# A change to a kernel

A Trainium2 kernel in Tile. Each change is traced through the code before it is run; then its result is given, and at the end why.

## The inputs

From the reference program:

~~~python
D_MODEL = 1024
BATCH = 1
SEQ = 512
DEPTH = 2
HEAD_DIM = 64
ROPE_THETA = 10000.0
RMS_EPS = 1e-6
NEG_INF = -1e30
FORCE_SCORE = 1e9
BAND_BLK = 128
DIL_GROUPS = ((128, 1), (512, 4), (2048, 16))
A_GROUPS = len(DIL_GROUPS)
A_HEADS = 4
A_WIDTH = A_GROUPS * A_HEADS * HEAD_DIM
A_OUT = A_HEADS * HEAD_DIM
NSA_HEADS = 8
NSA_KV = 2
NSA_REP = NSA_HEADS // NSA_KV
NSA_Q_WIDTH = NSA_HEADS * HEAD_DIM
NSA_KV_WIDTH = NSA_KV * HEAD_DIM
NSA_BRANCHES = 3
CMP_LEN = 32
CMP_STRIDE = 16
CMP_HID = 256
SEL_LEN = 64
SEL_TOPK = 16
SEL_QBLK = 64
WIN_LEN = 512
D_FF = 2816
CONV_W = 3
N_MOD = 6
IN_SIZES = (A_WIDTH, A_WIDTH, A_WIDTH, NSA_Q_WIDTH,
            NSA_KV_WIDTH, NSA_KV_WIDTH, NSA_KV_WIDTH, NSA_KV_WIDTH, NSA_KV_WIDTH, NSA_KV_WIDTH,
            NSA_HEADS * NSA_BRANCHES, D_MODEL, D_MODEL)
N_IN = sum(IN_SIZES)
kernel_name = 'hybrid_dilated_nsa_convffn_adaln_block'
_drawn_inputs = setup_inputs
def setup_inputs(seed: int = 0) -> dict:
    key = jax.random.key(seed)
    ks = jax.random.split(key, 24)
    f32 = jnp.float32
    D = D_MODEL
    def nrm(k, shape, std):
        return jax.random.normal(k, shape, f32) * std
    return {
        'x': nrm(ks[0], (BATCH, SEQ, D), 1.0),
        'c': nrm(ks[1], (BATCH, D), 1.0),
        'norm1_g': 1.0 + nrm(ks[2], (DEPTH, D), 0.02),
        'norm2_g': 1.0 + nrm(ks[3], (DEPTH, D), 0.02),
        'final_g': 1.0 + nrm(ks[4], (D,), 0.02),
        'w_mod': nrm(ks[5], (DEPTH, D, N_MOD * D), 0.5 * D ** -0.5),
        'b_mod': nrm(ks[6], (DEPTH, N_MOD * D), 0.01),
        'w_in': nrm(ks[7], (DEPTH, D, N_IN), D ** -0.5),
        'cmp_pe_k': nrm(ks[8], (DEPTH, CMP_LEN, HEAD_DIM), 0.1),
        'cmp_pe_v': nrm(ks[9], (DEPTH, CMP_LEN, HEAD_DIM), 0.1),
        'cmp_w1_k': nrm(ks[10], (DEPTH, CMP_LEN * HEAD_DIM, CMP_HID), (CMP_LEN * HEAD_DIM) ** -0.5),
        'cmp_w2_k': nrm(ks[11], (DEPTH, CMP_HID, HEAD_DIM), CMP_HID ** -0.5),
        'cmp_w1_v': nrm(ks[12], (DEPTH, CMP_LEN * HEAD_DIM, CMP_HID), (CMP_LEN * HEAD_DIM) ** -0.5),
        'cmp_w2_v': nrm(ks[13], (DEPTH, CMP_HID, HEAD_DIM), CMP_HID ** -0.5),
        'w_br_a': nrm(ks[14], (DEPTH, A_OUT, D), A_OUT ** -0.5),
        'w_br_b': nrm(ks[15], (DEPTH, NSA_Q_WIDTH, D), NSA_Q_WIDTH ** -0.5),
        'w_out': nrm(ks[16], (DEPTH, D, D), D ** -0.5),
        'w_up': nrm(ks[17], (DEPTH, D, 2 * D_FF), D ** -0.5),
        'conv_w': nrm(ks[18], (DEPTH, CONV_W, 2 * D_FF), 0.5),
        'conv_b': nrm(ks[19], (DEPTH, 2 * D_FF), 0.01),
        'w_down': nrm(ks[20], (DEPTH, D_FF, D), D_FF ** -0.5),
    }
def setup_inputs(seed=0):
    import zlib
    import numpy as np
    out = dict(_drawn_inputs(seed))
    spreads = {}
    factors = {'norm1_g': 8.0,
     'norm2_g': 8.0,
     'final_g': 2.875,
     'b_mod': 6.003,
     'cmp_pe_k': 8.0,
     'cmp_pe_v': 7.875,
     'cmp_w1_k': 4.229,
     'cmp_w2_k': 4.299,
     'conv_b': 8.0}
    for name, (base, spread) in spreads.items():
        noise = np.random.default_rng([zlib.crc32(name.encode()), seed]).standard_normal(out[name].shape)
        drawn = base * np.exp(spread * noise) if base else spread * noise
        out[name] = jnp.asarray(drawn.astype(out[name].dtype))
    for name, factor in factors.items():
        out[name] = (out[name] * factor).astype(out[name].dtype)
    return out
~~~

## The kernel

This version passes the check below. Parts that the changes do not touch are left out, as marked.

~~~python
from contextlib import ExitStack, contextmanager
import numpy as np
import concourse.bass as bass
import concourse.tile as tile
from concourse import mybir
from concourse._compat import with_exitstack
F32 = mybir.dt.float32
F32R = mybir.dt.float32r
AF = mybir.ActivationFunctionType
ALU = mybir.AluOpType
AX = mybir.AxisListType
P = 128
S = 512
D = 1024
NB = S // P
KD = D // P
DEPTH = 2
HD = 64
DFF = 2816
NF = DFF // P
NU = 2 * NF
NCMP = 31
NEG = -1e30
EPS = 1e-6
C_TRI = 0
C_G0 = C_TRI + 512
C_G2 = C_G0 + 256
C_CM = C_G2 + P
C_VAL = C_CM + 4 * 32
C_COSN = C_VAL + 4
C_SINN = C_COSN + 256
C_COSP = C_SINN + 256
C_SINP = C_COSP + 256
C_END = C_SINP + 256
def shape_constants():
    t = np.zeros((P, C_END), np.float32)
    q = np.arange(P)[:, None]
    k = np.arange(P)[None, :]
    tri = np.where(k <= q, 0.0, NEG)
    t[:, C_TRI + 384:C_TRI + 512] = tri
    t[:, C_G0:C_G0 + P] = np.where(k >= q, 0.0, NEG)
    t[:, C_G0 + P:C_G0 + 2 * P] = tri
    t[:, C_G2:C_G2 + P] = np.where((k <= q) & ((q - k) % 4 == 0), 0.0, NEG)
    n = np.arange(32)
    for b in range(NB):
        tok = b * P + np.arange(P)
        ok = (16 * n[None, :] + 31 <= tok[:, None]) & (n[None, :] < NCMP)
        t[:, C_CM + 32 * b:C_CM + 32 * b + 32] = np.where(ok, 0.0, NEG)
        t[:, C_VAL + b] = ok.any(1)
    inv = (np.float32(1.0) / (np.float32(10000.0) ** (np.arange(0, HD, 2, dtype=np.float32) / np.float32(HD)))).astype(np.float32)
    ang = np.arange(S, dtype=np.float32)[:, None] * inv[None, :]
    cos, sin = np.cos(ang).astype(np.float32), np.sin(ang).astype(np.float32)
    cos2 = np.concatenate([cos, cos], 1)
    sin2 = np.concatenate([-sin, sin], 1)
    for src, nat, per in ((cos2, C_COSN, C_COSP), (sin2, C_SINN, C_SINP)):
        t[:, nat:nat + 256] = src.reshape(NB, P, HD).transpose(1, 0, 2).reshape(P, 256)
        t[:, per:per + 256] = src.reshape(P, NB, HD).reshape(P, 256)
    idn = np.concatenate([np.eye(P), np.ones((P, P))], 1).astype(np.float32)
    return {"consts": t, "idn": idn}
def together(*gens):
    gens = list(gens)
    while gens:
        for g in list(gens):
            if next(g, gens) is gens:
                gens.remove(g)
class Trunk:
    KEEP = dict(st=3, wh=2, wl=2, h=16, tmp=3)
    SLOTS = {
        "Y": dict(o=8, dq=12),
        "AT": dict(a=18, v=4, p=8, pt=4, dk=6, cst=1, kch=1, kcl=1, z32=1, sig=1, sall=2, sw=2, sz=1, stN=1, stP=1,
                   s16=4, hid=1, hidT=1, zv=1, w2=1, vc=1, den=8, nm=8),
        "ME": dict(yy=22, m=16, gate=2),
        "FF": dict(act=44, gate=2, wr=16),
        "ST": dict(macc=4, ms=16),
    }
    WIDE = ("wr", "ms", "macc")
    PBUFS = dict(mm=4, at=4)
    def __init__(self, ctx, tc, io, dbg=None):
        self.tc, self.nc, self.io, self.dbg = tc, tc.nc, io, dbg or {}
        self.keep = ctx.enter_context(tc.tile_pool(name="keep", bufs=1, side="right"))
        self.ps = ctx.enter_context(tc.tile_pool(name="ps", bufs=1, space=bass.MemoryType.PSUM))
        self.dr = ctx.enter_context(tc.tile_pool(name="dr", bufs=1, space=bass.MemoryType.DRAM))
        self.tags = {}
        self.n = 0
    @contextmanager
    def scope(self, name):
        with self.tc.tile_pool(name=name, bufs=1, side="left", reuse_waits="tile") as pool:
            old = dict(self.tags)
            for tag, n in self.SLOTS[name].items():
                self.tags[tag] = (pool, n // 2 if tag in self.WIDE else n)
            yield
            self.tags = old
    def t(self, tag, shape, dt=F32, bufs=None):
        self.n += 1
        pool, n = self.tags.get(tag, (self.keep, bufs or self.KEEP.get(tag)))
        return pool.tile(shape, dt, tag=tag, name=f"{tag}_{self.n}", bufs=n)
    def pt(self, tag, shape=None):
        self.n += 1
        return self.ps.tile(shape or [P, 512], F32, tag=tag, name=f"p{tag}_{self.n}", bufs=self.PBUFS[tag])
    def dump(self, name, ap):
        if name in self.dbg:
            self.nc.sync.dma_start(self.dbg[name], ap)
    def load_x(self, b, half):
        self.x[b, half] = self.t("h", [P, 512])
        self.nc.sync.dma_start(self.x[b, half], self.xd[b * P:(b + 1) * P, half * 512:half * 512 + 512])
    def setup(self):
        nc, io = self.nc, self.io
# ... lines 108 to 119 left out
        for b in range(NB):
            for half in range(2):
                self.load_x(b, half)
        p0 = self.pt("at")
        nc.tensor.transpose(p0[:, 0:KD], crow, self.ident[0:KD, 0:KD])
        cc = self.t("cc", [P, KD], bufs=1)
# ... lines 126 to 129 left out
        nc.vector.scalar_tensor_tensor(th, th, 1.0, cc, op0=ALU.add, op1=ALU.mult)
        nc.vector.tensor_scalar(self.sc, th, 0.5, None, op0=ALU.mult)
        self.nhalf = self.t("nhalf", [P, 1], bufs=1)
        nc.vector.memset(self.nhalf, -0.5)
        p1 = self.pt("at")
        nc.tensor.transpose(p1[:, 0:P], rows[:, 0, :], self.ident)
        vc = self.t("veccol", [P, P], bufs=1)
        nc.vector.tensor_copy(vc, p1[:, 0:P])
        self.bmc = lambda l, g, k, n: vc[:, l * 48 + g * KD + k:l * 48 + g * KD + k + n]
        self.ngc = lambda l, which, k, n: vc[:, 96 + 16 * which + 8 * l + k:96 + 16 * which + 8 * l + k + n]
    def setup_late(self):
        nc, io = self.nc, self.io
        rows = self.t("st", [P, 5, P])
        off = {}
        for i, name in enumerate(("cmp_pe_k", "cmp_pe_v")):
            o = off[name] = 32 * i
            nc.sync.dma_start(rows[o:o + 32, 0, :], io[name].rearrange("l (a b) d -> (l a) (b d)", b=2))
            half = io[name].rearrange("l (a b) d -> (l a) b d", b=2)
            nc.sync.dma_start(rows[o:o + 32, 1, 0:64], half[:, 1, :])
            nc.sync.dma_start(rows[o:o + 32, 1, 64:128], half[:, 0, :])
        cw = io["conv_w"].rearrange("l w (k p) -> (l w k) p", p=P)
        cb = io["conv_b"].rearrange("l (k p) -> (l k) p", p=P)
# ... lines 152 to 155 left out
        cols = self.t("cols", [P, 128 + 352], bufs=1)
        p1 = self.pt("at")
        nc.tensor.transpose(p1[:, 0:64], rows[0:64, 0, :], self.ident[0:64, 0:64])
        nc.tensor.transpose(p1[:, 64:128], rows[0:64, 1, :], self.ident[0:64, 0:64])
        p2 = self.pt("at")
        nc.tensor.transpose(p2[:, 0:128], rows[:, 2, :], self.ident)
        nc.tensor.transpose(p2[:, 128:256], rows[:, 3, :], self.ident)
        nc.tensor.transpose(p2[:, 256:352], rows[0:96, 4, :], self.ident[0:96, 0:96])
        nc.vector.tensor_copy(cols[:, 0:128], p1[:, 0:128])
        nc.vector.tensor_copy(cols[:, 128:480], p2[:, 0:352])
        self.pec = lambda s, l: cols[:, off["cmp_pe_" + s] + 16 * l:off["cmp_pe_" + s] + 16 * l + 16]
        self.pesw = lambda s, l: cols[:, 64 + off["cmp_pe_" + s] + 16 * l:64 + off["cmp_pe_" + s] + 16 * l + 16]
        self.cwc = lambda l, w, k: cols[:, 128 + (l * 3 + w) * NU + k:128 + (l * 3 + w) * NU + k + 1]
        self.cbc = lambda l, k: cols[:, 128 + 264 + l * NU + k:128 + 264 + l * NU + k + 1]
    def mod_part(self, l, g, c0, n, tags):
        nc, io = self.nc, self.io
        acc = self.t(tags[0], [P, n])
        nk = min(KD, 1024 // n) if tags[1] in self.WIDE else 1
        for k0 in range(0, KD, nk):
            w = self.t(tags[1], [P, nk, n])
            nc.sync.dma_start(w, io["w_mod"][l, k0 * P:(k0 + nk) * P, g * D + c0:g * D + c0 + n].rearrange("(k p) c -> p k c", p=P))
            for k in range(k0, k0 + nk):
                if k == 0:
                    nc.vector.tensor_scalar(acc, w[:, 0], self.sc[:, 0:1], None, op0=ALU.mult)
                else:
                    nc.vector.scalar_tensor_tensor(acc, w[:, k - k0], self.sc[:, k:k + 1], acc, op0=ALU.mult, op1=ALU.add)
        p = self.pt("at")
        for j in range(n // P):
            nc.tensor.matmul(p[:, j:j + 1], acc[:, j * P:(j + 1) * P], self.ones[:, 0:1], start=True, stop=True)
        return p[:, 0:n // P], self.bmc(l, g, c0 // P, n // P)
    def mod_affine(self, l, which, AB, c0, n, tags):
        nc = self.nc
        A, B = AB
        s = slice(c0 // P, (c0 + n) // P)
        p, b = self.mod_part(l, 3 * which + 1, c0, n, tags)
        nc.vector.tensor_tensor(A[:, s], p, b, op=ALU.add)
        nc.vector.scalar_tensor_tensor(A[:, s], A[:, s], 1.0, self.ngc(l, which, c0 // P, n // P), op0=ALU.add, op1=ALU.mult)
        p, b = self.mod_part(l, 3 * which, c0, n, tags)
        nc.vector.tensor_tensor(B[:, s], p, b, op=ALU.add)
    def new_AB(self):
        return self.t("modA", [P, KD], bufs=3), self.t("modB", [P, KD], bufs=3)
    def mod_gate(self, l, which, n, tags):
        nc = self.nc
        row = self.dr.tile([D], F32, tag="gd", name=f"gd{l}{which}", bufs=2)
        gc = self.t("gcol", [P, KD], bufs=2)
        for c0 in range(0, D, n):
            p, b = self.mod_part(l, 3 * which + 2, c0, n, tags)
            nc.vector.tensor_tensor(gc[:, c0 // P:(c0 + n) // P], p, b, op=ALU.add)
        nc.sync.dma_start(row.rearrange("(k p) -> p k", p=P), gc)
        return row
    def row_bc(self, row):
        out = []
        for half in range(2):
            g = self.t("gate", [P, 512])
            self.nc.sync.dma_start(g, row[half * 512:half * 512 + 512].partition_broadcast(P))
            out.append(g)
        return out
    def rstd(self, b):
        nc = self.nc
        ss = self.t("ss", [P, 2], bufs=4)
        for half in range(2):
            junk = self.t("tmp", [P, 512])
            nc.scalar.activation(junk, self.x[b, half], AF.Square, accum_out=ss[:, half:half + 1])
        nc.vector.tensor_tensor(ss[:, 0:1], ss[:, 0:1], ss[:, 1:2], op=ALU.add)
        nc.vector.tensor_scalar(ss[:, 0:1], ss[:, 0:1], 1.0 / D, EPS, op0=ALU.mult, op1=ALU.add)
        r = self.t("rs", [P, 1], bufs=4)
        nc.gpsimd.tensor_tensor(r, ss[:, 0:1], self.nhalf, op=ALU.pow)
        return r
    def norm_rows(self, blocks, tag):
        out = []
        for b in blocks:
            r = self.rstd(b)
            xn = []
            for half in range(2):
                t = self.t(tag, [P, 512])
                self.nc.vector.tensor_scalar(t, self.x[b, half], r, None, op0=ALU.mult)
                xn.append(t)
            out.append(xn)
        return out
    def norm_chunk(self, xn, k, b0, AB, HL):
        nc = self.nc
        n = len(xn) * P
        c = slice(b0 * P, b0 * P + n)
        p = self.pt("at")[:, 0:n]
        for b in range(len(xn)):
            nc.tensor.transpose(p[:, b * P:(b + 1) * P], xn[b][k // 4][:, (k % 4) * P:(k % 4 + 1) * P], self.ident)
        hh, hl = HL[0][k], HL[1][k]
        A, B = AB[0][:, k:k + 1], AB[1][:, k:k + 1]
        f = self.t("tmp", [P, S])[:, 0:n]
        nc.scalar.activation(hh[:, c], p, AF.Identity, scale=A, bias=B)
        nc.vector.tensor_scalar(f, p, A, B, op0=ALU.mult, op1=ALU.add)
        (nc.gpsimd if k % 2 else nc.vector).tensor_tensor(hl[:, c], f, hh[:, c].bitcast(F32), op=ALU.subtract)
    def new_H(self):
        H = ([], [])
        for k in range(KD):
            for x in H:
                x.append(self.t("h", [P, S], F32R))
        return H
    def norm(self, AB, tag):
        xn = self.norm_rows((0, 1), tag)
        H = self.new_H()
        for k in range(6):
            self.norm_chunk(xn, k, 0, AB, H)
        xm = self.norm_rows((2, 3), tag)
        for k in (6, 7):
            self.norm_chunk(xn, k, 0, AB, H)
        for k in range(KD):
            self.norm_chunk(xm, k, 2, AB, H)
        return H
    def split(self, st, shape, tags=("wh", "wl")):
        hi = self.t(tags[0], shape, F32R)
        lo = self.t(tags[1], shape, F32R)
        self.nc.scalar.activation(hi, st, AF.Copy)
        self.nc.vector.tensor_sub(lo, st, hi.bitcast(F32))
        return hi, lo
    def w_tok(self, src, k0, nk, segs, N, tags=("wh", "wl")):
        st = self.t("st", [P, nk, N])
        off = 0
        for c0, c1 in segs:
            self.nc.sync.dma_start(st[:, :, off:off + c1 - c0],
                                   src[k0 * P:(k0 + nk) * P, c0:c1].rearrange("(k p) c -> p k c", p=P))
            off += c1 - c0
        return self.split(st, [P, nk, N], tags)
    def mm3(self, out, sh, sl, mh, ml, first, last):
        nc = self.nc
        nc.tensor.matmul(out, sh, mh, start=first, stop=False)
        nc.tensor.matmul(out, sh, ml, start=False, stop=False)
        nc.tensor.matmul(out, sl, mh, start=False, stop=last)
    def proj_steps(self, src, segs, H, evac, perm=False, tags="mm", resident=0, rtag=None):
        N = sum(b - a for a, b in segs)
        ps = [self.pt(tags) for _ in range(NB)]
        nk = len(H[0])
        def mm(b, k, w, e):
            s = slice(b, S, 4) if perm else slice(b * P, (b + 1) * P)
            self.mm3(ps[b][:, :N], H[0][k][:, s], H[1][k][:, s], w[0][:, e, :], w[1][:, e, :], k == 0, k == nk - 1)
        for k0 in range(0, nk - resident, 2):
            w = self.w_tok(src, k0, 2, segs, N)
            for k in (k0, k0 + 1):
                for b in range(NB):
                    mm(b, k, w, k - k0)
            yield
        if resident:
            r = 2 if rtag in self.WIDE else 1
            ws = [self.w_tok(src, k0, r, segs, N, (rtag, rtag)) for k0 in range(nk - resident, nk, r)]
            for bs in ((0, 1), (2, 3)):
                for k in range(nk - resident, nk):
                    for b in bs:
                        mm(b, k, ws[(k - nk + resident) // r], k % r)
                for b in bs:
                    evac(b, ps[b])
        else:
            for b in range(NB):
                evac(b, ps[b])
        yield
    def proj_tok(self, *args, **kw):
        for _ in self.proj_steps(*args, **kw):
            pass
    def proj_feat(self, src, c0, H, out):
        wh, wl = self.w_tok(src, 0, KD, [(c0, c0 + P)], P)
        for k in range(KD):
            self.mm3f(out, wh[:, k], wl[:, k], H[0][k], H[1][k], k == 0, k == KD - 1)
    def proj_feat_halves(self, src, cols, H, tags):
        ws = [self.w_tok(src, 0, KD, [(c0, c0 + P)], P, tags) for c0 in cols]
        ps = [self.pt("mm") for _ in cols]
        for half in range(2):
            s = slice(half * 256, half * 256 + 256)
            for (wh, wl), p in zip(ws, ps):
                for k in range(KD):
                    self.mm3f(p[:, s], wh[:, k], wl[:, k], H[0][k][:, s], H[1][k][:, s], k == 0, k == KD - 1)
        return ps
    def mm3f(self, out, wh, wl, hh, hl, first, last):
        nc = self.nc
        nc.tensor.matmul(out, wh, hh, start=first, stop=False)
        nc.tensor.matmul(out, wh, hl, start=False, stop=False)
        nc.tensor.matmul(out, wl, hh, start=False, stop=last)
    def rope_terms(self, a, m, src, cosc, sinc, b, nh):
        nc = self.nc
        co = self.cst[:, cosc + b * HD:cosc + (b + 1) * HD]
        si = self.cst[:, sinc + b * HD:sinc + (b + 1) * HD]
        s4 = src.rearrange("p (h u f) -> p h u f", u=2, f=32)
        si4 = si.rearrange("p (u f) -> p u f", u=2)[:, None, :, :].to_broadcast([P, nh, 2, 32])
        nc.vector.tensor_tensor(m.rearrange("p (h u f) -> p h u f", u=2, f=32), s4[:, :, ::-1, :], si4, op=ALU.mult)
        co3 = co[:, None, :].to_broadcast([P, nh, HD])
        nc.vector.tensor_tensor(a.rearrange("p (h f) -> p h f", f=HD), src.rearrange("p (h f) -> p h f", f=HD), co3, op=ALU.mult)
    def qs_pair(self, blocks, tag):
        nc = self.nc
        p = self.pt("at")
        for b in range(NB):
            nc.tensor.transpose(p[:, b * P:(b + 1) * P], blocks[b], self.ident)
        out = []
        for h in range(2):
# ... lines 347 to 349 left out
            nc.vector.tensor_sub(o[z, :], p[a, :], o[a, :].bitcast(F32))
            out.append(o)
        return out
    def k_dup(self, blocks, tag):
        nc = self.nc
        p = self.pt("at")
        for b in range(NB):
            nc.tensor.transpose(p[:, b * P:(b + 1) * P], blocks[b].rearrange("p u d -> p (u d)"), self.ident)
        kh = self.t(tag, [P, S], F32R)
        kl = self.t(tag, [P, S], F32R)
        nc.scalar.activation(kh, p, AF.Copy)
        nc.vector.tensor_sub(kl, p, kh.bitcast(F32))
        return kh, kl
    def softmax_rows(self, ps, mask, pout, negm, den):
        nc = self.nc
        nc.vector.tensor_tensor_reduce(out=pout, in0=ps, in1=mask, scale=-0.125, scalar=3e38, op0=ALU.add, op1=ALU.min,
                                       accum_out=negm)
        nc.scalar.activation(pout, pout, AF.Exp, bias=negm, scale=-1.0, accum_out=den)
    def hilo(self, src, hi, lo, scale=1.0):
        nc = self.nc
        nc.scalar.activation(hi, src, AF.Copy, scale=scale)
        if scale == 1.0:
            nc.vector.tensor_sub(lo, src, hi.bitcast(F32))
        else:
            nc.vector.scalar_tensor_tensor(lo, src, scale, hi.bitcast(F32), op0=ALU.mult, op1=ALU.subtract)
    def dil_proj(self, l, H, g):
        nc, W = self.nc, self.io["w_in"][l]
        qk = [self.t("dq", [P, 512]) for b in range(NB)]
        kd = [self.t("dq", [P, 4, 2, HD]) for b in range(NB)]
        def ev(b, p):
            nc.scalar.activation(qk[b], p, AF.Copy)
            tmp = self.t("tmp", [P, 512])
            self.rope_terms(qk[b], tmp, qk[b], C_COSP if g else C_COSN, C_SINP if g else C_SINN, b, 8)
            x, m = (z[:, 256:].rearrange("p (h f) -> p h f", f=HD)[:, :, None, :].to_broadcast([P, 4, 2, HD]) for z in (qk[b], tmp))
            nc.gpsimd.tensor_tensor(kd[b], x, m, op=ALU.add)
            nc.vector.tensor_add(qk[b][:, 0:256], qk[b][:, 0:256], tmp[:, 0:256])
        return qk, kd, self.proj_steps(W, [(256 * g, 256 * g + 256), (768 + 256 * g, 1024 + 256 * g)], H, ev, perm=g > 0)
    def dil_heads(self, g, qk, kd, V, out):
        nc, cst = self.nc, self.cst
        st = self.stN if g == 0 else self.stP[:, :, g - 1, :]
# ... lines 390 to 469 left out
    def values0(self, l, H):
        nc = self.nc
        V0 = [v[:, e] for v in (self.t("v", [P, 2, 256]) for _ in range(2)) for e in range(2)]
        sig = self.t("sig", [P, NB, 24], bufs=1)
        def ev(b, p):
            nc.scalar.activation(sig[:, b, :], p[:, 256:280], AF.Tanh, scale=0.5)
            nc.scalar.activation(V0[b], p[:, 0:256], AF.Copy)
        yield V0
        yield from self.proj_steps(self.io["w_in"][l], [(1536, 1792), (3584, 3608)], H, ev)
        nc.vector.tensor_scalar(sig, sig, 1.0, 0.5, op0=ALU.add, op1=ALU.mult)
        self.sg = sig.rearrange("p b (h r) -> p b h r", r=3)
    def values12(self, l, H):
        V12 = [self.t("v", [P, 512]) for b in range(NB)]
        yield [v[:, 0:256] for v in V12], [v[:, 256:512] for v in V12]
        yield from self.proj_steps(self.io["w_in"][l], [(1792, 2304)], H,
                                   lambda b, p: self.nc.scalar.activation(V12[b], p, AF.Copy), perm=True)
    def dil_combine(self, l, O):
        nc = self.nc
        sd = self.dr.tile([S, 24], F32, tag="sd", name=f"sd{l}", bufs=1)
        nc.sync.dma_start(sd[:, 0:8].rearrange("(i p) c -> p i c", p=P), self.stN)
        nc.sync.dma_start(sd[:, 8:24].rearrange("(p b) c -> p b c", b=NB), self.stP.rearrange("p b g c -> p b (g c)"))
        Wt = []
        for view in (sd.rearrange("(i p) c -> p i c", p=P), sd.rearrange("(p b) c -> p b c", b=NB)):
            st = self.t("sall", [P, NB, 24], bufs=2)
            nc.sync.dma_start(st, view)
            sv = st.rearrange("p b (g s h) -> p b g s h", g=3, s=2)
            mn = self.t("s16", [P, NB, 4], bufs=4)
            nc.vector.tensor_tensor(mn, sv[:, :, 0, 0, :], sv[:, :, 1, 0, :], op=ALU.min)
            nc.vector.tensor_tensor(mn, mn, sv[:, :, 2, 0, :], op=ALU.min)
            e = self.t("sw", [P, NB, 3, 4], bufs=2)
            nc.vector.tensor_tensor(e, mn[:, :, None, :].to_broadcast([P, NB, 3, 4]), sv[:, :, :, 0, :], op=ALU.subtract)
            nc.scalar.activation(e, e, AF.Exp)
            z = self.t("sz", [P, NB, 3, 4], bufs=1)
            nc.vector.tensor_tensor(z, e, sv[:, :, :, 1, :], op=ALU.mult)
            zs = self.t("s16", [P, NB, 4], bufs=4)
            nc.vector.tensor_tensor(zs, z[:, :, 0, :], z[:, :, 1, :], op=ALU.add)
            nc.vector.tensor_tensor(zs, zs, z[:, :, 2, :], op=ALU.add)
            nc.vector.reciprocal(zs, zs)
            nc.vector.tensor_tensor(e, e, zs[:, :, None, :].to_broadcast([P, NB, 3, 4]), op=ALU.mult)
            Wt.append(e)
        y = [self.t("o", [P, S]) for c in range(2)]
        for hp in range(2):
            for g in range(3):
                w = Wt[min(g, 1)][:, :, g, 2 * hp:2 * hp + 2, None].to_broadcast([P, NB, 2, HD])
                nc.vector.tensor_tensor(O[g][hp], O[g][hp], w, op=ALU.mult)
            nc.vector.tensor_add(O[1][hp], O[1][hp], O[2][hp])
            pn, pp = self.pt("at"), self.pt("at", [P, NB, P])
            for b in range(NB):
                nc.tensor.transpose(pn[:, b * P:(b + 1) * P], O[0][hp][:, b].rearrange("p u d -> p (u d)"), self.ident)
                nc.tensor.transpose(pp[:, b], O[1][hp][:, b].rearrange("p u d -> p (u d)"), self.ident)
            yn = self.t("tmp", [P, 512])
            nc.scalar.activation(yn, pn, AF.Copy)
            nc.vector.tensor_tensor(y[hp].rearrange("p (i b) -> p b i", b=NB), pp, yn.rearrange("p (i b) -> p b i", b=NB), op=ALU.add)
        return y
    def cmp_blocks(self, l, H):
        nc = self.nc
        T2 = {}
        ps = self.proj_feat_halves(self.io["w_in"][l], (2816, 2944), H, ("wh", "wl"))
        for which, p in zip("kv", ps):
            t2 = [self.t("dq", [P, 8, 62]) for _ in range(2)]
            for g in range(2):
                for par in range(2):
                    v = p[g * 64:g * 64 + 64, :].rearrange("p (m e) -> p m e", e=16)
                    pe = (self.pec if g == par else self.pesw)(which, l)[g * 64:g * 64 + 64]
                    for c in range(2):
                        nc.vector.tensor_tensor(t2[c][par * 64:par * 64 + 64, :, g * 31:g * 31 + 31],
                                                v[:, c:31 + c, par::2].rearrange("p n a -> p a n"),
                                                pe[:, 8 * c:8 * c + 8, None].to_broadcast([64, 8, 31]), op=ALU.add)
            T2[which] = t2
        return T2
    def compress(self, l, T2, KC):
        nc, io = self.nc, self.io
        for which in "kv":
            t2 = T2[which]
            ph = self.pt("at")
            for j in range(8):
                w1 = self.t("a", [P, 2, 256])
                nc.sync.dma_start(w1, io["cmp_w1_" + which][l, j * 256:(j + 1) * 256, :].rearrange("(k p) c -> p k c", p=P))
                for a in range(2):
                    nc.tensor.matmul(ph[0:62, 0:256], t2[j // 4][:, 2 * (j % 4) + a, :], w1[:, a, :],
                                     start=j + a == 0, stop=j + a == 8)
                if j % 4 == 3:
                    yield
            hid = self.t("hid", [62, 256], bufs=1)
            nc.scalar.activation(hid, ph[0:62, 0:256], AF.Tanh, scale=0.5)
            nc.vector.scalar_tensor_tensor(hid, hid, 1.0, ph[0:62, 0:256], op0=ALU.add, op1=ALU.mult)
            pt = self.pt("at")
            for c in range(2):
                nc.tensor.transpose(pt[:, c * 64:c * 64 + 62], hid[:, c * P:(c + 1) * P], self.ident[0:62, 0:62])
            hT = self.t("hidT", [P, 2, 62], bufs=1)
            nc.vector.tensor_scalar(hT, pt[:, 0:128].rearrange("p (c n) -> p c n", c=2)[:, :, 0:62], 0.5, None, op0=ALU.mult)
            w2 = self.t("w2", [P, 2, 2, HD], bufs=1)
            for c in range(2):
                nc.sync.dma_start(w2[:, :, c, :], io["cmp_w2_" + which][l].rearrange("(k p) c -> p k c", p=P))
            po = self.pt("at")
            if which == "k":
                for c in range(2):
                    nc.tensor.matmul(po[:, 0:62], w2[:, c].rearrange("p u d -> p (u d)"), hT[:, c], start=c == 0, stop=c == 1)
                kch = self.t("kch", [P, 2, 32], F32R, bufs=1)
                kcl = self.t("kcl", [P, 2, 32], F32R, bufs=1)
                z = self.t("z32", [P, 2, 32], bufs=1)
                nc.vector.memset(z, 0.0)
                nc.vector.tensor_copy(z[:, :, 0:31], po[:, 0:62].rearrange("p (g n) -> p g n", g=2))
                self.hilo(z, kch, kcl)
                KC["k"] = (kch, kcl)
            else:
                for g in range(2):
                    for c in range(2):
                        nc.tensor.matmul(po[0:31, g * HD:(g + 1) * HD], hT[:, c, g * 31:(g + 1) * 31], w2[:, c, 0], start=c == 0, stop=c == 1)
                vc = self.t("vc", [32, 2, P], F32R, bufs=1)
                z = self.t("zv", [32, 2, HD], bufs=1)
                nc.vector.memset(z, 0.0)
                nc.vector.tensor_copy(z[0:31], po[0:31, 0:128].rearrange("p (g d) -> p g d", g=2))
                self.hilo(z, vc[:, :, 0:HD], vc[:, :, HD:P])
                KC["v"] = vc
            yield
    def nsa_keys(self, l, H, V, kd):
        nc = self.nc
        for b in range(NB):
            V.append(self.t("a", [P, 2, 2, P], F32R))
        for g in range(2):
            for bb in range(2):
                kd[g, bb] = self.t("dq", [P, 2, 2, 2, HD])
        def ev(b, p):
            kk = self.t("tmp", [P, 256])
            v = p.rearrange("p (r s c) -> p r s c", r=2, s=2)
            nc.scalar.activation(kk.rearrange("p (r c) -> p r c", r=2), v[:, :, 0, :], AF.Copy)
            vv = v[:, :, 1, :].rearrange("p r (g d) -> p r g d", g=2)
            nc.scalar.activation(V[b][:, :, :, 0:HD], vv, AF.Copy)
            nc.vector.tensor_sub(V[b][:, :, :, HD:P], vv, V[b][:, :, :, 0:HD].bitcast(F32))
            tmp = self.t("tmp", [P, 512])[:, 0:256]
            self.rope_terms(kk, tmp, kk, C_COSN, C_SINN, b, 4)
            for g in range(2):
                x, m = (z.rearrange("p (r g d) -> p r g d", r=2, g=2)[:, :, g, None, :].to_broadcast([P, 2, 2, HD]) for z in (kk, tmp))
                nc.gpsimd.tensor_tensor(kd[g, b // 2][:, b % 2], x, m, op=ALU.add)
        yield from self.proj_steps(self.io["w_in"][l], [(3072, 3584)], H, ev)
    def nsa_queries(self, l, H, KC, qr, PC):
        nc, cst, sg = self.nc, self.cst, self.sg
        qn = [self.t("dq", [P, 512]) for b in range(NB)]
        for g in range(2):
            for bb in range(2):
                qr[g, bb] = self.t("dq", [P, 2, 256])
        def ev(b, p):
            nc.scalar.activation(qn[b], p, AF.Copy)
            t, m = self.t("tmp", [P, 512]), self.t("tmp", [P, 512])
            self.rope_terms(t, m, qn[b], C_COSN, C_SINN, b, 8)
            for g in range(2):
                c = slice(g * 256, g * 256 + 256)
                nc.vector.tensor_tensor(qr[g, b // 2][:, b % 2], t[:, c], m[:, c], op=ALU.add)
        yield from self.proj_steps(self.io["w_in"][l], [(2304, 2816)], H, ev)
        for g in range(2):
            p = self.pt("at", [P, NB, 4, 32])
            for hp in range(2):
                qs = self.qs_pair([qn[b][:, (2 * g + hp) * P:(2 * g + hp + 1) * P] for b in range(NB)], "dk")
                for u in range(2):
                    for b in range(NB):
                        o = p[:, b, 2 * hp + u, :]
                        nc.tensor.matmul(o, qs[u][:, b * P:(b + 1) * P], KC["k"][0][:, g], start=True, stop=False)
                        nc.tensor.matmul(o, qs[u][:, b * P:(b + 1) * P], KC["k"][1][:, g], start=False, stop=True)
            pc = self.t("a", [P, NB, 4, 32])
            cm = cst[:, C_CM:C_CM + 128].rearrange("p (b n) -> p b n", b=4)[:, :, None, :].to_broadcast([P, NB, 4, 32])
            nc.vector.tensor_tensor(pc, p, cm, op=ALU.add)
            mx = self.t("s16", [P, NB, 4])
            nc.vector.tensor_reduce(mx, pc, op=ALU.max, axis=AX.X)
            nc.vector.tensor_tensor(pc, pc, mx[:, :, :, None].to_broadcast([P, NB, 4, 32]), op=ALU.subtract)
            nc.scalar.activation(pc, pc, AF.Exp, scale=0.125)
            den = self.t("s16", [P, NB, 4])
            nc.vector.tensor_reduce(den, pc, op=ALU.add, axis=AX.X)
            nc.vector.reciprocal(den, den)
            nc.vector.tensor_tensor(den, den, sg[:, :, 4 * g:4 * g + 4, 0], op=ALU.mult)
            nc.vector.tensor_tensor(den, den, cst[:, C_VAL:C_VAL + 4, None].to_broadcast([P, NB, 4]), op=ALU.mult)
            nc.vector.tensor_tensor(pc, pc, den[:, :, :, None].to_broadcast([P, NB, 4, 32]), op=ALU.mult)
            PC.append(pc)
            yield
    def nsa(self, KC, V, kd, qr, PC, y):
        nc, cst, sg = self.nc, self.cst, self.sg
        KT, QS, OP = {}, {}, {}
        def prep(g):
            for r in range(2):
                KT[g, r] = self.k_dup([kd[g, b // 2][:, b % 2, r] for b in range(NB)], "a")
            QS[g] = []
            for hp in range(2):
                QS[g] += self.qs_pair([qr[g, b // 2][:, b % 2, hp * P:(hp + 1) * P] for b in range(NB)], "a")
            for c in range(2):
                y.append(self.t("o", [P, S]))
        def probs(g, i, r, out):
            n = P * (i + 1)
# ... lines 657 to 659 left out
            for h in range(4):
                p = self.pt("at")
                q = QS[g][h][:, i * P:(i + 1) * P]
                nc.tensor.matmul(p[:, :n], q, kh[:, :n], start=True, stop=False)
                nc.tensor.matmul(p[:, :n], q, kl[:, :n], start=False, stop=True)
                pp = self.t("p", [P, 512])
                nm = self.t("nm", [P, 1])
                self.softmax_rows(p[:, :n], tri, pp[:, :n], nm, den[:, h:h + 1])
                out.append(pp)
                yield
            w = self.t("den", [P, 4])
            nc.vector.reciprocal(w, den)
            nc.vector.tensor_tensor(w, w, sg[:, i, 4 * g:4 * g + 4, 1 + r], op=ALU.mult)
            for h in range(4):
                nc.vector.tensor_scalar(out[h][:, :n], out[h][:, :n], w[:, h:h + 1], None, op0=ALU.mult)
        def pv(o, src, v, rows, first, last):
            p = self.pt("at")
            for h in range(4):
                nc.tensor.transpose(p[rows, h * P:(h + 1) * P], src(h), self.ident)
            th, tl = self.t("pt", [P, 512], F32R), self.t("pt", [P, 512], F32R)
            self.hilo(p[rows], th[rows], tl[rows])
            nc.tensor.matmul(o, v, th[rows], start=first, stop=False)
            nc.tensor.matmul(o, v, tl[rows], start=False, stop=last)
        def values(g, i, r, Ps):
            if r == 0:
                OP[g, i] = self.pt("at")
            o = OP[g, i]
            for j in range(i + 1):
                pv(o, lambda h: Ps[h][:, j * P:(j + 1) * P], V[j][:, r, g, :], slice(0, P), r + j == 0, False)
                yield
            if r == 0:
                return
            pv(o, lambda h: PC[g][:, i, h, :], KC["v"][:, g, :], slice(0, 32), False, True)
            ol = self.t("tmp", [P, 512])
            nc.scalar.activation(ol[0:64, :], o[64:128, :], AF.Copy)
            o4 = o.rearrange("p (c u q) -> p c u q", c=2, u=2)
            l4 = ol.rearrange("p (c u q) -> p c u q", c=2, u=2)
            for c in range(2):
                for u in range(2):
                    nc.vector.tensor_tensor(y[2 * g + c][u * 64:u * 64 + 64, i * P:(i + 1) * P], o4[0:64, c, u, :],
                                            l4[0:64, c, u, :], op=ALU.add)
            yield
        before = iter(())
        for g in range(2):
            prep(g)
            for i in range(NB):
                for r in range(2):
                    Ps = []
                    together(probs(g, i, r, Ps), before)
                    before = values(g, i, r, Ps)
                    yield
        together(before)
        yield
    def gates(self, l, H, G):
        W = self.io["w_in"][l]
        for m in range(KD):
            for c0 in (3608, 4632):
                pg = self.pt("mm")
                self.proj_feat(W, c0 + m * P, H, pg)
                sg = self.t("dq", [P, S])
                self.nc.scalar.activation(sg, pg, AF.Tanh, scale=0.5)
                G.append(sg)
                yield
    def merge(self, l, G, yA, yB):
        nc, io = self.nc, self.io
        M = ([], [])
        Y = []
        for ys in (yA, yB):
            hl = ([], [])
            for y in ys:
                hi, lo = self.t("yy", [P, S], F32R), self.t("yy", [P, S], F32R)
                self.hilo(y, hi, lo)
                hl[0].append(hi)
                hl[1].append(lo)
            Y.append(hl)
        for m2 in range(4):
            wa = self.w_tok(io["w_br_a"][l], 0, 2, [(m2 * 256, m2 * 256 + 256)], 256)
            wb = self.w_tok(io["w_br_b"][l], 0, 4, [(m2 * 256, m2 * 256 + 256)], 256)
            for m in (2 * m2, 2 * m2 + 1):
                cs = slice((m % 2) * P, (m % 2 + 1) * P)
                parts = []
                for x, w in ((0, wa), (1, wb)):
                    py = self.pt("at")
                    nk = len(Y[x][0])
                    for k in range(nk):
                        self.mm3f(py, w[0][:, k, cs], w[1][:, k, cs], Y[x][0][k], Y[x][1][k], k == 0, k == nk - 1)
                    sg = G[2 * m + x]
                    nc.vector.scalar_tensor_tensor(sg, sg, 1.0, py, op0=ALU.add, op1=ALU.mult)
                    parts.append(sg)
                nc.vector.tensor_add(parts[0], parts[0], parts[1])
                hi, lo = self.t("m", [P, S], F32R), self.t("m", [P, S], F32R)
                self.hilo(parts[0], hi, lo, 0.5)
                M[0].append(hi)
                M[1].append(lo)
        return M
    def residual(self, src, Hs, gate, rtag, spill=True):
        nc = self.nc
        new = self.dr.tile([S, D], F32, tag="xd", name=f"xd_{self.n}", bufs=2) if spill else None
        for b in range(NB):
            for half in range(2):
                self.load_x(b, half)
        gate = self.row_bc(gate)
        for half in range(2):
            cs = slice(half * 512, half * 512 + 512)
            def ev(b, p):
                t = self.t("tmp", [P, 512])
                nc.vector.tensor_tensor(t, p, gate[half], op=ALU.mult)
                x = self.x[b, half]
                nc.vector.tensor_add(x, x, t)
                if spill:
                    nc.sync.dma_start(new[b * P:(b + 1) * P, cs], x)
            self.proj_tok(src, [(half * 512, half * 512 + 512)], Hs, ev, tags=("mm", "at")[half], resident=8 * half, rtag=rtag)
        self.xd = new
    def ffn(self, l, H):
        nc, io = self.nc, self.io
        act = ([], [])
        W = io["w_up"][l]
        early = {}
        cols = (0, NF, 1, NF + 1)
        for c, p in zip(cols, self.proj_feat_halves(W, [c * P for c in cols], H, ("wr", "wr"))):
            early[c] = p
        for j in range(NF):
            u2 = self.t("wr", [P, 2, S])
            for e, col in enumerate((j, NF + j)):
                p = early.get(col)
                if p is None:
                    p = self.pt("mm")
                    self.proj_feat(W, col * P, H, p)
                u = u2[:, e]
                nc.scalar.activation(u, p, AF.Identity, scale=self.cwc(l, 2, col), bias=self.cbc(l, col))
                nc.vector.scalar_tensor_tensor(u[:, 1:], p[:, :S - 1], self.cwc(l, 1, col), u[:, 1:], op0=ALU.mult, op1=ALU.add)
                nc.vector.scalar_tensor_tensor(u[:, 2:], p[:, :S - 2], self.cwc(l, 0, col), u[:, 2:], op0=ALU.mult, op1=ALU.add)
            ug, uv = u2[:, 0], u2[:, 1]
            t = self.t("tmp", [P, 512])
            nc.scalar.activation(t, ug, AF.Tanh, scale=0.5)
            nc.vector.scalar_tensor_tensor(t, t, 1.0, ug, op0=ALU.add, op1=ALU.mult)
            nc.vector.tensor_tensor(uv, uv, t, op=ALU.mult)
            hi, lo = self.t("act", [P, S], F32R), self.t("act", [P, S], F32R)
            self.hilo(uv, hi, lo, 0.5)
            act[0].append(hi)
            act[1].append(lo)
        return act
    def run(self):
        nc, io = self.nc, self.io
        self.setup()
        AB = self.new_AB()
        for l in range(DEPTH):
            with self.scope("Y"):
                if l == 0:
                    with self.scope("ST"):
                        xn = self.norm_rows(range(NB), "dq")
                        H = self.new_H()
                        d0 = None
                        for kp in range(4):
                            self.mod_affine(0, 0, AB, kp * 256, 256, ("macc", "ms"))
                            for k in (2 * kp, 2 * kp + 1):
                                self.norm_chunk(xn, k, 0, AB, H)
                            if kp == 0:
                                self.setup_late()
                            d0 = d0 or self.dil_proj(l, H, 0)
                            next(d0[2])
                        T2 = None
                else:
                    H = self.norm(AB, "dq")
                    T2 = self.cmp_blocks(l, H)
                    d0 = self.dil_proj(l, H, 0)
                with self.scope("AT"):
                    self.cst = self.t("cst", [P, C_END])
                    nc.sync.dma_start(self.cst, io["consts"])
                    self.stN, self.stP = self.t("stN", [P, NB, 8]), self.t("stP", [P, NB, 2, 8])
                    low = ("a", "a")
                    together(d0[2])
                    v0 = self.values0(l, H)
                    V0 = next(v0)
                    T2 = T2 or self.cmp_blocks(l, H)
                    together(v0)
                    gate1 = self.mod_gate(l, 0, 512, low)
                    d1 = self.dil_proj(l, H, 1)
                    O0, O1, O2, KC, VN, kd, qr, PC, G, yB = [], [], [], {}, [], {}, {}, [], [], []
                    together(self.dil_heads(0, *d0[:2], V0, O0), d1[2])
                    v12 = self.values12(l, H)
                    V1, V2 = next(v12)
                    together(v12, self.compress(l, T2, KC))
                    AB = self.new_AB()
                    for c0 in (0, 512):
                        self.mod_affine(l, 1, AB, c0, 512, low)
                    d2 = self.dil_proj(l, H, 2)
                    together(self.dil_heads(1, *d1[:2], V1, O1), d2[2])
                    together(self.dil_heads(2, *d2[:2], V2, O2), self.nsa_keys(l, H, VN, kd))
                    together(self.nsa_queries(l, H, KC, qr, PC))
                    yA = self.dil_combine(l, (O0, O1, O2))
                    together(self.nsa(KC, VN, kd, qr, PC, yB), self.gates(l, H, G))
                with self.scope("ME"):
                    M = self.merge(l, G, yA, yB)
                    self.residual(io["w_out"][l], M, gate1, "yy")
            if l == 0 and "x1" in self.dbg:
                for b in range(NB):
                    for hf in range(2):
                        nc.sync.dma_start(self.dbg["x1"][b * P:(b + 1) * P, hf * 512:hf * 512 + 512], self.x[b, hf])
            with self.scope("FF"):
                H = self.norm(AB, "act")
                act = self.ffn(l, H)
                gate2 = self.mod_gate(l, 1, 1024, ("wr", "wr"))
                if l + 1 < DEPTH:
                    AB = self.new_AB()
                    self.mod_affine(l + 1, 0, AB, 0, 1024, ("wr", "wr"))
                self.residual(io["w_down"][l], act, gate2, "wr", l + 1 < DEPTH)
                if l + 1 == DEPTH:
                    fg = self.row_bc(io["final_g"])
                    for b in range(NB):
                        r = self.rstd(b)
                        for half in range(2):
                            o = self.t("act", [P, 512])
                            nc.vector.scalar_tensor_tensor(o, self.x[b, half], r, fg[half], op0=ALU.mult, op1=ALU.mult)
                            nc.sync.dma_start(io["out"][0, b * P:(b + 1) * P, half * 512:half * 512 + 512], o)
@with_exitstack
def trunk_kernel(ctx: ExitStack, tc: tile.TileContext, io, dbg=None):
    Trunk(ctx, tc, io, dbg).run()
_INS = ["x", "c", "norm1_g", "norm2_g", "final_g", "w_mod", "b_mod", "w_in", "cmp_pe_k", "cmp_pe_v",
        "cmp_w1_k", "cmp_w2_k", "cmp_w1_v", "cmp_w2_v", "w_br_a", "w_br_b", "w_out", "w_up",
        "conv_w", "conv_b", "w_down"]
def kernel(**inputs):
    import concourse.bacc as _bacc
    from concourse.bass_utils import run_bass_kernel_spmd as _run
    nc = _bacc.Bacc("TRN2", target_bir_lowering=False, num_devices=1)
    arrays, io = {}, {}
    for name in _INS:
        a = np.ascontiguousarray(inputs[name])
        arrays[f"in_{name}_dram"] = a
        io[name] = nc.dram_tensor(f"in_{name}_dram", a.shape, mybir.dt.from_np(a.dtype), kind="ExternalInput").ap()
    for name, a in shape_constants().items():
        arrays[f"{name}_dram"] = a
        io[name] = nc.dram_tensor(f"{name}_dram", a.shape, F32, kind="ExternalInput").ap()
    io["out"] = nc.dram_tensor("out_0_dram", (1, S, D), F32, kind="ExternalOutput").ap()
    with tile.TileContext(nc) as tc:
        trunk_kernel(tc, io)
    r = _run(nc, [arrays], core_ids=[0])
    return r.results[0]["out_0_dram"]
~~~

## The check

Each version is built for the chip and then run in the instruction-level simulator with its race detector on. The run must end, and the outputs must be finite and agree with the reference within bounds. A version can fail by a data race, a semaphore race, a deadlock, NaN or inf, wrong values, a read of memory that it has not written, or a refusal by the build. The simulator fills memory that was never written with NaN and refuses most reads of bytes that still belong to an earlier tile. Tile gives a tile its slot at its first write; tiles of one tag take their slots in the order in which the code first writes them, while other ready work may be reordered; a deadlock over slots is found when the kernel is built. The race detector takes semaphore waits and drains, with what follows from them, as order. Queue order serves between TensorE's matmuls and transposes, except in the row-tile case below; on another engine it does not order a compute instruction's write after an earlier compute instruction's read, whatever the distance. It also counts as data races, when nothing orders them, two engines on one PSUM bank and 32-partition quadrant, reads included; two matmuls from different row tiles of one tiling mode into one bank and quadrant; and two Pool instructions in which different Q7 cores both read or both write the same 16 partitions, the cores being counted from each operand's start partition. A wait on an engine's compute instruction covers its earlier compute instructions. Most reads of SBUF or PSUM bytes last written under another tensor's name are refused, padding included.

## Change 1, to the kernel above

~~~diff
--- before.py
+++ after.py
@@ -1,4 +1,5 @@
 from contextlib import ExitStack, contextmanager
+from itertools import chain
 import numpy as np
 import concourse.bass as bass
 import concourse.tile as tile
@@ -57,6 +58,11 @@
         t[:, per:per + 256] = src.reshape(P, NB, HD).reshape(P, 256)
     idn = np.concatenate([np.eye(P), np.ones((P, P))], 1).astype(np.float32)
     return {"consts": t, "idn": idn}
+def part(gen, n):
+    for i in range(n):
+        next(gen, None)
+        if i % 2:
+            yield
 def together(*gens):
     gens = list(gens)
     while gens:
@@ -179,6 +185,7 @@
                     nc.vector.tensor_scalar(acc, w[:, 0], self.sc[:, 0:1], None, op0=ALU.mult)
                 else:
                     nc.vector.scalar_tensor_tensor(acc, w[:, k - k0], self.sc[:, k:k + 1], acc, op0=ALU.mult, op1=ALU.add)
+            yield
         p = self.pt("at")
         for j in range(n // P):
             nc.tensor.matmul(p[:, j:j + 1], acc[:, j * P:(j + 1) * P], self.ones[:, 0:1], start=True, stop=True)
@@ -187,22 +194,23 @@
         nc = self.nc
         A, B = AB
         s = slice(c0 // P, (c0 + n) // P)
-        p, b = self.mod_part(l, 3 * which + 1, c0, n, tags)
+        p, b = yield from self.mod_part(l, 3 * which + 1, c0, n, tags)
         nc.vector.tensor_tensor(A[:, s], p, b, op=ALU.add)
         nc.vector.scalar_tensor_tensor(A[:, s], A[:, s], 1.0, self.ngc(l, which, c0 // P, n // P), op0=ALU.add, op1=ALU.mult)
-        p, b = self.mod_part(l, 3 * which, c0, n, tags)
+        p, b = yield from self.mod_part(l, 3 * which, c0, n, tags)
         nc.vector.tensor_tensor(B[:, s], p, b, op=ALU.add)
     def new_AB(self):
         return self.t("modA", [P, KD], bufs=3), self.t("modB", [P, KD], bufs=3)
-    def mod_gate(self, l, which, n, tags):
-        nc = self.nc
-        row = self.dr.tile([D], F32, tag="gd", name=f"gd{l}{which}", bufs=2)
+    def gate_row(self):
+        self.n += 1
+        return self.dr.tile([D], F32, tag="gd", name=f"gd{self.n}", bufs=2)
+    def mod_gate(self, l, which, row, n, tags):
+        nc = self.nc
         gc = self.t("gcol", [P, KD], bufs=2)
         for c0 in range(0, D, n):
-            p, b = self.mod_part(l, 3 * which + 2, c0, n, tags)
+            p, b = yield from self.mod_part(l, 3 * which + 2, c0, n, tags)
             nc.vector.tensor_tensor(gc[:, c0 // P:(c0 + n) // P], p, b, op=ALU.add)
         nc.sync.dma_start(row.rearrange("(k p) -> p k", p=P), gc)
-        return row
     def row_bc(self, row):
         out = []
         for half in range(2):
@@ -768,7 +776,8 @@
                 nc.vector.tensor_add(x, x, t)
                 if spill:
                     nc.sync.dma_start(new[b * P:(b + 1) * P, cs], x)
-            self.proj_tok(src, [(half * 512, half * 512 + 512)], Hs, ev, tags=("mm", "at")[half], resident=8 * half, rtag=rtag)
+            yield from self.proj_steps(src, [(half * 512, half * 512 + 512)], Hs, ev, tags=("mm", "at")[half],
+                                       resident=8 * half, rtag=rtag)
         self.xd = new
     def ffn(self, l, H):
         nc, io = self.nc, self.io
@@ -811,7 +820,7 @@
                         H = self.new_H()
                         d0 = None
                         for kp in range(4):
-                            self.mod_affine(0, 0, AB, kp * 256, 256, ("macc", "ms"))
+                            together(self.mod_affine(0, 0, AB, kp * 256, 256, ("macc", "ms")))
                             for k in (2 * kp, 2 * kp + 1):
                                 self.norm_chunk(xn, k, 0, AB, H)
                             if kp == 0:
@@ -833,25 +842,25 @@
                     V0 = next(v0)
                     T2 = T2 or self.cmp_blocks(l, H)
                     together(v0)
-                    gate1 = self.mod_gate(l, 0, 512, low)
+                    gate1, ABn = self.gate_row(), self.new_AB()
+                    mods = chain(self.mod_gate(l, 0, gate1, 512, low), *(self.mod_affine(l, 1, ABn, c0, 512, low) for c0 in (0, 512)))
                     d1 = self.dil_proj(l, H, 1)
                     O0, O1, O2, KC, VN, kd, qr, PC, G, yB = [], [], [], {}, [], {}, {}, [], [], []
-                    together(self.dil_heads(0, *d0[:2], V0, O0), d1[2])
+                    together(self.dil_heads(0, *d0[:2], V0, O0), d1[2], part(mods, 16))
                     v12 = self.values12(l, H)
                     V1, V2 = next(v12)
-                    together(v12, self.compress(l, T2, KC))
-                    AB = self.new_AB()
-                    for c0 in (0, 512):
-                        self.mod_affine(l, 1, AB, c0, 512, low)
+                    together(v12, self.compress(l, T2, KC), part(mods, 16))
+                    AB = ABn
                     d2 = self.dil_proj(l, H, 2)
-                    together(self.dil_heads(1, *d1[:2], V1, O1), d2[2])
+                    together(self.dil_heads(1, *d1[:2], V1, O1), d2[2], part(mods, 16))
+                    together(mods)
                     together(self.dil_heads(2, *d2[:2], V2, O2), self.nsa_keys(l, H, VN, kd))
                     together(self.nsa_queries(l, H, KC, qr, PC))
                     yA = self.dil_combine(l, (O0, O1, O2))
                     together(self.nsa(KC, VN, kd, qr, PC, yB), self.gates(l, H, G))
                 with self.scope("ME"):
                     M = self.merge(l, G, yA, yB)
-                    self.residual(io["w_out"][l], M, gate1, "yy")
+                    together(self.residual(io["w_out"][l], M, gate1, "yy"))
             if l == 0 and "x1" in self.dbg:
                 for b in range(NB):
                     for hf in range(2):
@@ -859,11 +868,12 @@
             with self.scope("FF"):
                 H = self.norm(AB, "act")
                 act = self.ffn(l, H)
-                gate2 = self.mod_gate(l, 1, 1024, ("wr", "wr"))
+                gate2 = self.gate_row()
+                mods = [self.mod_gate(l, 1, gate2, 1024, ("wr", "wr"))]
                 if l + 1 < DEPTH:
                     AB = self.new_AB()
-                    self.mod_affine(l + 1, 0, AB, 0, 1024, ("wr", "wr"))
-                self.residual(io["w_down"][l], act, gate2, "wr", l + 1 < DEPTH)
+                    mods.append(self.mod_affine(l + 1, 0, AB, 0, 1024, ("wr", "wr")))
+                together(self.residual(io["w_down"][l], act, gate2, "wr", l + 1 < DEPTH), chain(*mods))
                 if l + 1 == DEPTH:
                     fg = self.row_bc(io["final_g"])
                     for b in range(NB):
~~~

### Trace

1. The hunks in order:
 - Import of `chain`; new `part(gen, n)`, which steps a generator n times and yields on every second step.
 - `mod_part` yields after each weight tile. It holds one `acc` tile (`tags[0]`) across those yields, then takes one PSUM tile of tag "at".
 - `mod_affine` and `mod_gate` become generators. `gate_row` makes the DRAM tile "gd" apart from its writer.
 - `residual` becomes a generator over `proj_steps`.
 - Setup drains `mod_affine` with `together`.
 - Scope AT: the gate and the two affine pieces go in `mods`, stepped beside `dil_heads`, `d1`, `v12`, `compress` and `d2`; tags "a", "at", modA, modB.
 - Scope ME drains `residual`.
 - Scope FF: `residual` is interleaved with `mod_gate` and, for l=0, with `mod_affine(l+1, ...)`; tags "wr", "at", "gd".

2. Plumbing. `return p[...], self.bmc(...)` inside a generator reaches `p, b = yield from ...`, so the values arrive. `together` uses `next(g, gens) is gens` as its end mark, and a plain yield gives None, so both fit. `part` uses `next(gen, None)`, which is harmless when `mods` has run out.

3. AT counts. Tag "a" is not in WIDE, so nk=1 and each `mod_part` yields 8 times. The gate has two chunks (16 yields) and the affine four parts (32), 48 in all. Three `part(mods, 16)` take 48 steps, and `together(mods)` finishes the tail. The gate row's DMA is issued on step 17, inside the second part. The ME residual comes after `together(mods)`, so gate1 is written before `row_bc(gate)` there.

4. AT slots. `acc` holds one of 18 "a" slots across yields; each w is read at once. `compress` takes one w1 at a time. In PSUM, p is taken, filled and read without a yield between, while `compress` holds `ph` across a yield. How many "at" tiles `dil_heads` holds across its yields is in lines left out, so that part cannot be counted; nothing printed exceeds the limits.

5. modA/modB have three buffers. `ABn` is taken while the older AB is no longer needed, its norm chunks having been traced already. `AB = ABn` is then read in FF after `together(mods)`. No fault.

6. FF, first round of `together(self.residual(...), chain(*mods))`. The residual goes first. Before its first yield it runs `gate = self.row_bc(gate)`, which issues DMAs reading `row[half * 512:...]` of gate2. The only writer is `nc.sync.dma_start(row.rearrange(...), gc)` at the end of `mod_gate`, reached in round 9. Is there an earlier writer under that name? `gate_row` only calls `self.dr.tile`. So the read precedes the write in program order, and dependencies follow program order: the gate tiles would be filled from bytes not yet written. This is a certain fault in both layers, unless the build stops sooner.

7. FF slots, l=0. `wr=16` and "wr" is in WIDE, so `n // 2` gives 8 slots. Does the interleaving fit them? The residual has nk=22. Half 0 (resident=0, tag "mm") yields after k0=0,2,...,20, 11 times, then evacuates and yields: rounds 1 to 12. Half 1 (resident=8, tag "at") yields for k0=0,...,12, 7 times: rounds 13 to 19. Round 20 runs the resident piece.

8. The mods in the same rounds: n=1024, so `nk = min(8, 1024 // 1024)` = 1, and there are 8 yields per part. The gate yields in rounds 1 to 8. In round 9 it finishes and the scale part begins, yielding in rounds 9 to 16. Round 17 finishes that part and opens the shift part, which yields in rounds 17, 18 and 19 with k=0,1,2 done. When the residual starts round 20, the shift `acc` is live in "wr", and its next accumulation, k=3, is still to be traced.

9. Round 20: `ws = [self.w_tok(src, k0, r, segs, N, (rtag, rtag)) for k0 in range(nk - resident, nk, r)]` with r=2 makes four pairs, thus 8 "wr" tiles. Can one be released before the eighth is written? The matmuls go `for bs in ((0, 1), (2, 3))`, and each pair of blocks walks all k from 14 to 21. The first pair's tiles are read again for blocks 2 and 3, after the last pair's tiles have been used for blocks 0 and 1. All 8 must be live together. With `acc` that is 9 tiles in 8 slots.

10. Could `acc` be freed first by reordering? It needs k=3 to 7, each with `w = self.t(tags[1], ...)` in "wr" whose first write comes after the eighth ws tile in code order, and tiles of one tag are first written in that order. So ws waits for `acc`, `acc` waits for a later w, and that w waits for ws. The cycle closes.

11. PSUM supports it. Half 1 holds four "at" tiles from round 13 to the evacuation in round 20, and `PBUFS` gives "at" 4. The scale part's `p = self.pt("at")` in round 17 must wait for an evacuation, which needs the resident weights. Until p is written the scale `acc` also keeps a "wr" slot. So two "wr" slots are stuck while ws needs 8: a second closed cycle.

12. For l=1 only the gate is chained. It ends in round 9, before half 1, so neither cycle arises there; step 6 remains. In the old code both mods had ended before `residual`, which left all 8 "wr" slots and all four "at" slots free.

13. Weighing: two faults are certain. The early read of gate2 would show as a read of unwritten memory when simulated. The slot cycle in layer 0's FF does not depend on data, and slot deadlocks are found when the kernel is built, ahead of any simulated read. The forecast is a deadlock over "wr" and "at"; the unwritten gate row is the alternative.

Verdict before the run: it deadlocks (chance of passing: 2 in 100).

### Result

The version produced NaN or inf.

~~~text
NonfiniteError: gd1538_7086 has 65536 nan elements, 100%
~~~

## Trying a fix

Step 6 found it: gd1538_7086 is a `gate_row` tile, and 65536 is 128 by 512, one half broadcast. The gate must load after its row's write, so in `ev`; mods must also finish before half 1, closing the cycles of steps 9 to 11.

~~~diff
--- before.py
+++ after.py
@@ -767,10 +767,12 @@
             for half in range(2):
                 self.load_x(b, half)
-        gate = self.row_bc(gate)
+        loaded = []
         for half in range(2):
             cs = slice(half * 512, half * 512 + 512)
             def ev(b, p):
                 t = self.t("tmp", [P, 512])
-                nc.vector.tensor_tensor(t, p, gate[half], op=ALU.mult)
+                if not loaded:
+                    loaded.extend(self.row_bc(gate))
+                nc.vector.tensor_tensor(t, p, loaded[half], op=ALU.mult)
                 x = self.x[b, half]
                 nc.vector.tensor_add(x, x, t)
@@ -874,5 +876,5 @@
                     AB = self.new_AB()
                     mods.append(self.mod_affine(l + 1, 0, AB, 0, 1024, ("wr", "wr")))
-                together(self.residual(io["w_down"][l], act, gate2, "wr", l + 1 < DEPTH), chain(*mods))
+                together(part(chain(*mods), 26), self.residual(io["w_down"][l], act, gate2, "wr", l + 1 < DEPTH))
                 if l + 1 == DEPTH:
                     fg = self.row_bc(io["final_g"])
~~~

With two steps a round, the gate row is written in round 5 and first read in round 12. The 25 steps of layer 0 end in round 13, before the residual takes its four "at" tiles there and its eight "wr" tiles in round 20. The two "gate" slots still suffice. The remaining risk is a fault in the attention interleaving, part of whose lines are left out; a pass is likely. Chance of passing: 87 in 100.

The patched version passed the check.

The run confirms that the NaN is gone; the patched version was not run on a chip. The patch cures the early read through the load in `ev`, but "mods must also finish before half 1, closing the cycles of steps 9 to 11" is false: the failing version was already built and simulated, so no slot cycle stood. The `part(chain(*mods), 26)` hunk is more order than needed and gives up the traced interleaving with half 1.

## Why change 1 failed

The deciding rule is that Tile's dependencies follow the order in which the code is traced, so a read traced before its only write waits for nothing; the check adds that unwritten memory holds NaN. Before the change, `mod_gate` ran whole and returned its row before `residual` started. Merge's `residual` stays safe, since `together(mods)` precedes it. A chip would be harmed: the reads still come first, so the gate would hold whatever that DRAM held (not run).

The trace in hindsight. Step 6 found the real cause, but step 13 put the deadlock ahead of it. The failing version was built and then simulated, so neither slot cycle existed. Step 9 is the first false one: "All 8 must be live together." It took `for bs in ((0, 1), (2, 3))` as the execution order.

Blocks 2 and 3 accumulate into their own `ps[b]`, and their matmuls for k=14 need only the first weight pair. The check says that other ready work may be reordered; first writes within a tag keep code order. So those matmuls can run before the last pair arrives, and the first pair can be freed while `acc` keeps its slot. Step 10 tested reordering for `acc` alone, so its "The cycle closes" is false as well, and so is step 13's "two faults are certain".

Step 11's second cycle also rests on "ws needs 8" and falls with it: the evacuation can be reached, and then an "at" slot opens for the scale part's p. The round counts in steps 7 and 8 stand.

The patched version paces `mods` two steps a round and ends them in round 13. That keeps the "wr" and "at" holdings apart, but it avoids a cycle that was not there.

To carry over. When a producer becomes a generator stepped beside its consumer, find the round in which each buffer is written and first read. Before calling a slot cycle certain, check whether later work, such as matmuls into other PSUM tiles, is already ready and can free a slot.
